# A change to a kernel

A Trainium2 kernel in Tile. Each change is traced through the code before it is run; then its result is given, and at the end why.

## The inputs

From the reference program:

~~~python
D_MODEL = 1024
BATCH = 1
SEQ = 1024
DEPTH = 2
DEC_BATCH = 1
DEC_SEQ = 32
PAST_LEN = 256
CHUNK = 64
N_MIXERS = 2
N_RET_LAYERS = (DEPTH + 1) // 2
N_GLA_LAYERS = DEPTH // 2
RET_HEADS = 4
RET_DK = D_MODEL // RET_HEADS
RET_DV = 2 * D_MODEL // RET_HEADS
RET_QK = RET_HEADS * RET_DK
RET_V = RET_HEADS * RET_DV
ROPE_BASE = 10000.0
GLA_HEADS = 4
GLA_DK = D_MODEL // 2 // GLA_HEADS
GLA_DV = D_MODEL // GLA_HEADS
GLA_QK = GLA_HEADS * GLA_DK
GLA_V = GLA_HEADS * GLA_DV
GLA_GATE_RANK = 16
GLA_TAU = 16.0
D_FF = 2816
CONV_W = 3
EPS = 1e-6
kernel_name = "hybrid_retention_gla_convffn_step"
_drawn_inputs = setup_inputs
def setup_inputs(seed: int = 0) -> dict:
    key = jax.random.key(seed)
    ks = jax.random.split(key, 24)
    nrm = lambda k, shape, s: jax.random.normal(k, shape, dtype=jnp.float32) * s
    D = D_MODEL
    return {
        "x_prompt": nrm(ks[0], (BATCH, SEQ, D), 1.0),
        "x_sample": nrm(ks[1], (DEC_BATCH, DEC_SEQ, D), 1.0),
        "state_ret": nrm(ks[2], (N_RET_LAYERS, DEC_BATCH, RET_HEADS, RET_DK, RET_DV), 0.5),
        "state_gla": nrm(ks[3], (N_GLA_LAYERS, DEC_BATCH, GLA_HEADS, GLA_DK, GLA_DV), 0.5),
        "cache_conv": nrm(ks[4], (DEPTH, DEC_BATCH, CONV_W - 1, 2 * D_FF), 1.0),
        "norm_mix": 1.0 + nrm(ks[5], (DEPTH, D), 0.02),
        "norm_ffn": 1.0 + nrm(ks[6], (DEPTH, D), 0.02),
        "norm_final": 1.0 + nrm(ks[7], (D,), 0.02),
        "ret_w_in": nrm(ks[8], (N_RET_LAYERS, D, 2 * RET_QK + 2 * RET_V), D ** -0.5),
        "ret_gn_g": 1.0 + nrm(ks[9], (N_RET_LAYERS, RET_HEADS, RET_DV), 0.02),
        "ret_w_out": nrm(ks[10], (N_RET_LAYERS, RET_V, D), RET_V ** -0.5),
        "gla_w_in": nrm(ks[11], (N_GLA_LAYERS, D, 2 * GLA_QK + 2 * GLA_V + GLA_GATE_RANK), D ** -0.5),
        "gla_w_a2": nrm(ks[12], (N_GLA_LAYERS, GLA_GATE_RANK, GLA_QK), GLA_GATE_RANK ** -0.5),
        "gla_b_a": nrm(ks[13], (N_GLA_LAYERS, GLA_QK), 0.01),
        "gla_norm_g": 1.0 + nrm(ks[14], (N_GLA_LAYERS, GLA_HEADS, GLA_DV), 0.02),
        "gla_w_out": nrm(ks[15], (N_GLA_LAYERS, GLA_V, D), GLA_V ** -0.5),
        "ffn_w_up": nrm(ks[16], (DEPTH, D, 2 * D_FF), D ** -0.5),
        "ffn_conv_w": nrm(ks[17], (DEPTH, CONV_W, 2 * D_FF), CONV_W ** -0.5),
        "ffn_conv_b": nrm(ks[18], (DEPTH, 2 * D_FF), 0.01),
        "ffn_w_down": nrm(ks[19], (DEPTH, D_FF, D), D_FF ** -0.5),
    }
def setup_inputs(seed=0):
    import zlib
    import numpy as np
    out = dict(_drawn_inputs(seed))
    spreads = {}
    factors = {'norm_final': 2.859,
     'ret_gn_g': 3.52,
     'gla_b_a': 8.0,
     'gla_norm_g': 6.459,
     'ffn_conv_b': 5.482}
    for name, (base, spread) in spreads.items():
        noise = np.random.default_rng([zlib.crc32(name.encode()), seed]).standard_normal(out[name].shape)
        drawn = base * np.exp(spread * noise) if base else spread * noise
        out[name] = __import__('jax').numpy.asarray(drawn.astype(out[name].dtype))
    for name, factor in factors.items():
        out[name] = (out[name] * factor).astype(out[name].dtype)
    return out
~~~

## The kernel

This version passes the check below. Parts that the changes do not touch are left out, as marked.

~~~python
from contextlib import ExitStack
import numpy as np
import concourse.bass as bass
import concourse.tile as tile
from concourse import mybir
from concourse._compat import with_exitstack
F32 = mybir.dt.float32
F32R = mybir.dt.float32r
U32 = mybir.dt.uint32
AF = mybir.ActivationFunctionType
ALU = mybir.AluOpType
PSUM = bass.MemoryType.PSUM
P = 128
D = 1024
KT = 8
TP = 1024
TS = 32
T = TP + TS
PAST = 256
CH = [(0, 352), (352, 352), (704, 352)]
TH = 264
CQ = [(c * TH, TH) for c in range(4)]
CM = [(0, 384), (384, 384), (768, 288)]
RH, RDK, RDV = 4, 256, 512
GH, GDK, GDV = 4, 128, 256
NF = 22
NUP = 44
NS = 16
NPAIR = 4
# ... lines 30 to 35 left out
    c0, n = CM[c]
# ... lines 37 to 44 left out
def trunk_kernel(ctx: ExitStack, tc: tile.TileContext, io):
    nc = tc.nc
    V, S, G, PE = nc.vector, nc.scalar, nc.gpsimd, nc.tensor
    def pool(name, bufs=1, **kw):
        return tc.tile_pool(name=name, bufs=bufs, reuse_waits="tile", **kw)
# ... lines 50 to 53 left out
    def const(name, shape, dt=F32, pl=None):
        t = (pl or cp).tile(shape, dt, tag=name, name=name)
        nc.sync.dma_start(t, io[name])
        return t
    def order(ins, after):
        tc.add_manual_dep(ins.ins, after.ins.name,
                          mybir.DependencyInfo(mybir.DependencyClass.NoSync,
                                               mybir.DependencyReason.DATA),
                          reason="activation tables")
    XA = bp.tile([P, 2 * KT * T], F32R, tag="XA", name="XA")
    xh, xl = [XA[:, j * KT * T:(j + 1) * KT * T].rearrange("p (k t) -> p k t", k=KT) for j in range(2)]
    R = bp.tile([P, T], F32, tag="R", name="R")
    rc = bp.tile([P, 12], F32, tag="rc", name="rc")
    gcol = const("gcol", [P, 5, KT])
# ... lines 68 to 70 left out
    def uid():
        cnt[0] += 1
        return cnt[0]
    def raw_tile(name):
        return wp.tile([P, D], F32, tag="raw", name=name, bufs=3)
    def w_tile(name):
        return wp.tile([P, D], F32R, tag="w", name=name, bufs=10)
    def load_w(src, dst=None, after=None):
        i = uid()
        raw = raw_tile(f"raw{i}")
        nc.sync.dma_start(raw, src)
        hi, lo = dst or (w_tile(f"whi{i}"), w_tile(f"wlo{i}"))
        ins = S.copy(hi, raw), V.tensor_tensor(lo, raw, hi.bitcast(F32), op=ALU.subtract)
        if after is not None:
            for a, b in zip(ins, after):
                order(a, b)
        return hi, lo
    ahead = {}
    def preload(*keys):
        for k in keys:
            ahead[k] = load_w(io[k[0]][k[1:]])
    def weights(*key):
        return ahead.pop(key) if key in ahead else load_w(io[key[0]][key[1:]])
    def proj(ps, w, c0, n):
        hi, lo = w
        for kt in range(KT):
            k = slice(kt * P, kt * P + P)
            rh = xh[:, kt, c0:c0 + n]
            PE.matmul(ps, hi[:, k], rh, start=kt == 0, stop=False)
            PE.matmul(ps, hi[:, k], xl[:, kt, c0:c0 + n], start=False, stop=False)
            mm = PE.matmul(ps, lo[:, k], rh, start=False, stop=kt == KT - 1)
        return mm
    sqb = [2]
    def sumsq(ss, kt, src, n, on_dve=False):
# ... lines 105 to 109 left out
        s_ = ss[kt % len(ss)]
# ... lines 111 to 119 left out
    def split_x(idx, src, kt, c0, n):
        g = gcol[:, idx, kt:kt + 1]
        ins = S.activation(xh[:, kt, c0:c0 + n], src, AF.Copy, scale=g)
        V.scalar_tensor_tensor(xl[:, kt, c0:c0 + n], src, g, xh[:, kt, c0:c0 + n].bitcast(F32),
                               op0=ALU.mult, op1=ALU.subtract)
        return ins
    last_r = [None]
    def rms_a(ss, c, ps, again=False, after=None):
# ... lines 128 to 132 left out
        for m in range(3):
            for s_ in ss:
                mm = PE.matmul(ps[:, m:m + 1], s_[:, m * P:m * P + P], ones[:, 0:1],
# ... lines 136 to 144 left out
        V.tensor_tensor(t_, r_, r_, op=ALU.mult)
        V.scalar_tensor_tensor(t_, t_, -0.5, m_, op0=ALU.mult, op1=ALU.mult)
        V.scalar_tensor_tensor(r_, t_, 1.5, r_, op0=ALU.add, op1=ALU.mult)
# ... lines 148 to 151 left out
    def rms_b(dg, c, ps, copy=True):
        c0, n = CM[c]
        mm = PE.matmul(ps[:, :n], ones, dg.rearrange("p m t -> p (m t)")[:, :n], start=True, stop=True)
# ... lines 155 to 157 left out
    def rms_row(ss, c0, n, ps, after=None, join=False):
# ... lines 159 to 162 left out
        ps = ps[:, :n]
        for j, s_ in enumerate(ss):
            mm = PE.matmul(ps, ones, s_[:, :n], start=j == 0, stop=j == len(ss) - 1)
# ... lines 166 to 173 left out
        V.tensor_tensor(t_, r_, r_, op=ALU.mult)
        V.scalar_tensor_tensor(t_, t_, -0.5, m_, op0=ALU.mult, op1=ALU.mult)
        V.scalar_tensor_tensor(r_, t_, 1.5, r_, op0=ALU.add, op1=ALU.mult)
# ... lines 177 to 183 left out
    def value_rows(ps, w, t0, xs):
        for kt in range(KT):
            hi, lo = w(kt)
            if t0 < TP:
# ... lines 188 to 190 left out
                PE.matmul(ps, xl[:, kt, t0:t0 + P], hi, start=False, stop=kt == KT - 1)
                continue
            if kt:
                PE.matmul(ps[:3 * TS], xs[:, kt, 0:3 * TS], lo, start=False, stop=False)
            PE.matmul(ps, xs[:, kt], hi, start=kt == 0, stop=kt == KT - 1)
            if kt == 0:
                PE.matmul(ps[:3 * TS], xs[:, kt, 0:3 * TS], lo, start=False, stop=False)
    def stack_left(dst, src, scale):
        a, b, c, d = [dst[j:j + TS] for j in range(0, P, TS)]
        S.activation(a, src, AF.Copy, scale=scale)
        V.scalar_tensor_tensor(b, src, scale, a.bitcast(F32), op0=ALU.mult, op1=ALU.subtract)
        S.activation(c, src, AF.Copy, scale=scale)
        S.activation(d, src, AF.Copy, scale=scale)
    def stack_v(dst, ps):
        l = slice(2 * TS, 3 * TS)
        return (S.activation(dst, ps, AF.Copy, scale=rc[:, 8:9]),
                V.scalar_tensor_tensor(dst[l], ps[l], rc[l, 8:9], dst[l].bitcast(F32),
# ... lines 208 to 214 stand in the diff
    gk = []
    def gla_constants(gp):
        ba = gp.tile([P, GH], F32, tag="ba", name="ba")
        smask = gp.tile([P, 384], F32, tag="smask", name="smask")
        dmask = gp.tile([P, P], F32, tag="dmask", name="dmask")
        lmask = gp.tile([P, 4, P // 2], U32, tag="lmask", name="lmask")
        wa = gp.tile([P, KT, 32], F32R, tag="wa", name="wa")
        w2s = gp.tile([96, GH * GDK], F32R, tag="w2s", name="w2s")
        gk.extend([ba, smask, dmask, lmask, wa, w2s])
# ... lines 224 to 227 left out
        war = raw_tile("war")[:, :P].rearrange("p (k a) -> p k a", k=KT)
        nc.sync.dma_start(war, io["w_ga"])
        S.copy(wa[:, :, 0:16], war)
        V.tensor_tensor(wa[:, :, 16:32], war, wa[:, :, 0:16].bitcast(F32), op=ALU.subtract)
        w2r = raw_tile("w2r")[:32, :GH * GDK]
        nc.sync.dma_start(w2r, io["w2s"])
# ... lines 234 to 239 stand in the diff
        nc.sync.dma_start(rg, io["w_dn"][l, p, q])
        nc.sync.dma_start(rv, io["w_dn"][l, p, q + NPAIR])
        a, b = slice(0, 512), slice(512, 1024)
        V.tensor_tensor(rv[:, a], rv[:, a], rv[:, b], op=ALU.add)
        V.tensor_tensor(rg[:, a], rv[:, a], rg[:, a], op=ALU.subtract)
        V.tensor_tensor(rg[:, b], rg[:, b], rg[:, a], op=ALU.subtract)
# ... lines 246 to 266 stand in the diff
            tcs = rk.tile([P, 2, 384], F32, tag="tcs", name=f"tc{i}")
            tsn = rk.tile([P, 2, 384], F32, tag="tsn", name=f"ts{i}")
            cb = cos[:, c0:c0 + n].unsqueeze(1).to_broadcast([P, 2, n])
# ... lines 270 to 280 stand in the diff
            for c, (c0, n) in enumerate(CM):
                xc = xp.tile([P, KT, 384], F32, tag="xc", name=f"xc{c0}")
                step = 2 if c == 0 else 8
                for kt in range(0, KT, step):
                    nc.sync.dma_start(xc[:, kt:kt + step, :n], io["xT"][:, kt:kt + step, c0:c0 + n])
                    if c == 0 and kt in (0, 6):
# ... lines 287 to 296 stand in the diff
                c0, n = CM[c]
                for kt in range(KT):
                    ins = split_x(0, xs[c][:, kt, :n], kt, c0, n)
                while copies:
                    order(copies.pop(), ins)
            def squares(c):
                stage[c] = new_ss(2)
                for kt in range(KT):
                    sumsq(stage[c], kt, xs[c][:, kt, :CM[c][1]], CM[c][1])
            def norm_first(c, after):
                stage[c] = rms_a(stage[c], c, rsm(f"pn{uid()}"), True, after)
            def norm_last(c, after):
                c0, n = CM[c]
# ... lines 310 to 316 stand in the diff
                mm = proj(ps[:, 0, :n], w01[0], c0, n)
# ... lines 318 to 324 stand in the diff
                    splits(c + 1)
                if c:
# ... lines 327 to 342 stand in the diff
            sl = rp.tile([P, 2, RDV], F32R, tag="Sl", name=f"Sl{i}", bufs=2)
# ... lines 344 to 359 stand in the diff
                i = uid()
                t0 = m * P
                L = P if m < 8 else TS
                c, off = m // 3, (m % 3) * P
                qv, kv = qs[c], ks[c]
                samp = m == 8
                li = 1 if samp else 0
                if m == 6:
                    s_in = raw_tile(f"S{i}").rearrange(
                        "p (d e) -> p d e", d=2)
                    nc.sync.dma_start(s_in, io["state_ret"][h].rearrange("(d p) e -> p d e", p=P))
                pss = pp.tile([P, 512], F32, tag="sm", name=f"pss{i}", bufs=2)
# ... lines 372 to 374 left out
                pm = rp.tile([P, P], F32, tag="pm", name=f"pm{i}", bufs=2)
                V.tensor_tensor(pm[:L, :L], pss[:L, :L], rmask[:L, h, :L], op=ALU.mult)
# ... lines 377 to 379 left out
                else:
                    pl = rp.tile([P, P], F32R, tag="pl", name=f"pl{i}", bufs=2)
                    S.copy(ph, pm)
                    V.tensor_tensor(pl, pm, ph.bitcast(F32), op=ALU.subtract)
                pk = pp.tile([P, 2, P], F32, tag="sm", name=f"pk{i}", bufs=2)
# ... lines 385 to 394 left out
                if m == 8:
                    st = s_in
# ... lines 397 to 425 left out
                pu = pp.tile([P, 2, RDV], F32, tag="pj", name=f"pu{i}", bufs=2)
# ... lines 427 to 438 left out
                sn = rp.tile([P, 2, RDV], F32, tag="S", name=f"Sn{i}", bufs=2)
                if cross:
                    V.scalar_tensor_tensor(sn, st, float(GAMMA[h] ** L), pu, op0=ALU.mult, op1=ALU.add)
                else:
                    S.copy(sn, pu)
                st = sn
                if m >= 7:
                    dst = io["o_ret_p"] if m == 7 else io["o_ret_s"]
                    nc.sync.dma_start(dst[h].rearrange("(d p) e -> p d e", p=P), sn)
                bs = rp.tile([P, 6], F32, tag="bs", name=f"bs{i}", bufs=2)
                mv = rp.tile([P, 2], F32, tag="mv", name=f"mv{i}", bufs=2)
                ab = rp.tile([P, 4], F32, tag="ab", name=f"ab{i}", bufs=2)
                V.bn_stats(bs[:L], po[:L])
                V.bn_aggr(mv[:L], bs[:L])
                V.tensor_scalar(ab[:L, 0:1], mv[:L, 1:2], rcol[:L, h, 3:4], EPS,
                                op0=ALU.mult, op1=ALU.add)
                S.activation(ab[:L, 1:2], ab[:L, 0:1], AF.Sqrt)
                V.reciprocal(ab[:L, 1:2], ab[:L, 1:2])
                V.tensor_tensor(ab[:L, 2:3], ab[:L, 1:2], rcol[:L, h, 2:3], op=ALU.mult)
                V.scalar_tensor_tensor(ab[:L, 3:4], mv[:L, 0:1], -1.0, ab[:L, 2:3],
                                       op0=ALU.mult, op1=ALU.mult)
# ... lines 460 to 469 stand in the diff
                    if end:
# ... lines 471 to 477 stand in the diff
                norm(rsm)
        tails.append(norm)
        es.close()
    def gla(closers):
        ba, smask, dmask, lmask, wa, w2s = gk
        es = ExitStack()
        g1 = es.enter_context(pool("g1"))
        pp = es.enter_context(pool("gps", space=PSUM))
        def t384(pl, tag, dt=F32, bufs=2, w=384):
            return pl.tile([P, w], dt, tag=tag, name=f"{tag}_{uid()}", bufs=bufs)
        wq, wk = {}, {}
        def groups_of(c):
            return [(0, 3, P)] if c < 2 else [(0, 2, P), (2, 3, TS)]
        def qk_products(h, c):
            c0, n = CM[c]
# ... lines 493 to 525 left out
        def weigh(h, c, bqk):
            b, q, k = bqk
            c0, n = CM[c]
            X = {}
# ... lines 530 to 561 left out
        def scores(h, c, w):
            q, k, X, qh, ql, kd, eL = w
# ... lines 564 to 609 left out
        wv = {}
# ... lines 611 to 698 left out
            def finish():
                attend(2)
                for m0, m1, L in groups:
                    m_ = ss[:L, m0:m1, 1]
                    r_ = ss[:L, m0:m1, 2]
                    t_ = ss[:L, m0:m1, 3]
                    V.tensor_scalar(m_, ss[:L, m0:m1, 0], 1.0 / GDV, EPS, op0=ALU.mult, op1=ALU.add)
                    expln(t_, m_, AF.Ln)
                    expln(r_, t_, AF.Exp, scale=-0.5)
                    V.tensor_tensor(t_, r_, r_, op=ALU.mult)
                    V.scalar_tensor_tensor(t_, t_, -0.5, m_, op0=ALU.mult, op1=ALU.mult)
                    V.scalar_tensor_tensor(r_, t_, 1.5, r_, op0=ALU.add, op1=ALU.mult)
                    for mi in range(m0, m1):
                        V.tensor_scalar(oraw[:L, mi], oraw[:L, mi], ss[:L, mi, 2:3], None, op0=ALU.mult)
# ... lines 713 to 736 left out
            ps = pp.tile([P, 512], F32, tag="pj", name=f"pa{c0}", bufs=2)
# ... lines 738 to 771 left out
    def run_tails(sm):
        while tails:
            tails.pop()(sm)
    def later(todo, k):
        for _ in range(min(k, len(todo))):
            todo.pop(0)()
    class Down:
# ... lines 779 to 793 left out
        def load(self, c, kt):
            if (c, kt) in self.ops:
                return
            c0, n = self.chunks[c]
            if kt not in self.keep:
                w = load_w(self.wsrc(kt))
            else:
                if kt not in self.kept:
                    self.kept[kt] = load_w(self.wsrc(kt), self.room("kw"))
                w = self.kept[kt]
            hr = self.room("hr")[:, :n]
            nc.sync.dma_start(hr, self.hsrc(kt)[:, c0:c0 + n])
            hh, hl = self.room("hh"), self.room("hl")
            S.copy(hh[:, :n], hr)
            V.tensor_tensor(hl[:, :n], hr, hh[:, :n].bitcast(F32), op=ALU.subtract)
            self.ops[c, kt] = w, (hh, hl)
        def run(self, room, evict, norm_a, norm_b, done, nxt=()):
            self.room = room
            nk, sm, keep = self.nk, self.sm, self.keep
            todo, ss, last = [], None, None
            for c, (c0, n) in enumerate(self.chunks):
# ... lines 815 to 822 left out
                def mm(i, nt):
                    if nt not in ps:
                        ps[nt] = sm("pd")
                    k = slice(nt * P, nt * P + P)
                    w, h = self.ops[c, kts[i]]
# ... lines 828 to 831 left out
                for i, kt in enumerate(kts):
                    self.load(c, kt)
                    if c == len(self.chunks) - 1 and i == nk - 3:
                        preload(*nxt)
                    if prev is None or i > J:
                        for nt in range(KT):
# ... lines 838 to 843 stand in the diff
                        for nt in range(KT - 1):
                            mm(i, nt)
                        if i == J - 1:
                            dg[0] = norm_a(c - 1, prev)
                    else:
                        first = 5 if norm_b else 3
                        for nt in range(first):
                            mm(i, nt)
                        if norm_b:
                            norm_b(c - 1, dg[0])
                        for k in range(J):
                            mm(k, KT - 1)
                        for nt in range(first, KT):
                            mm(i, nt)
# ... lines 858 to 864 stand in the diff
        rooms = [XA[:, o * sz:(o + 1) * sz] for o in range(8)] + [XB[:, o * sz:(o + 1) * sz] for o in range(6)]
        rooms = [r.rearrange("p (j k t) -> p j k t", j=2, k=4) for r in rooms]
        return [dict(zip(ORD, rooms[7 * s:7 * s + 7])) for s in range(2)]
    def x_sums(X, x1, x2):
        lo, hi = slice(0, 4), slice(4, 8)
        b11, b21, b12, b22 = x1[:, lo], x1[:, hi], x2 and x2[:, lo], x2 and x2[:, hi]
        def split(o, v):
            def run():
                S.copy(X[o][:, 0], v)
                V.tensor_tensor(X[o][:, 1], v, X[o][:, 0].bitcast(F32), op=ALU.subtract)
            return run
        def minus(d, a, b):
            return lambda: V.tensor_tensor(d, a, b, op=ALU.subtract)
        if x2 is None:
            return [split(1, b11), split(2, b21)]
# ... lines 880 to 918 stand in the diff
            self.l, self.X, self.sm, self.room, self.early = l, X, sm, room, early
            self.stg = [AR[:, o:o + KT * TH].rearrange("p (k t) -> p k t", k=KT) for o in SX]
            self.out = [AR[:, o:o + 4 * TH] for o in (0, 4 * TH)]
            self.res = [AR[:, o:o + 4 * TH] for o in (8288, 8288 + 4 * TH)]
            self.W, self.todo = {}, []
        def staged(self, p, s, j):
            c0 = CQ[2 * s + j][0]
            nc.sync.dma_start(self.stg[j], scr_h[KT * p:KT * p + KT, :, c0:c0 + TH].rearrange("k p t -> p k t"))
        def operands(self, s):
            X = self.X[s]
            lo, hi = slice(0, 4), slice(4, 8)
            b11, b21, b12, b22 = [x[:, k] for x in self.stg for k in (lo, hi)]
            def split(o, v):
                def run():
                    S.copy(X[o][:, 0], v)
                    V.tensor_tensor(X[o][:, 1], v, X[o][:, 0].bitcast(F32), op=ALU.subtract)
                return run
            def minus(d, a, b):
                return lambda: V.tensor_tensor(d, a, b, op=ALU.subtract)
            self.todo += [split(1, b11), minus(b12, b12, b11), split(2, b21), split(5, b12), minus(b12, b22, b12),
                          split(6, b12), minus(b11, b12, b11), split(7, b11), minus(b21, b12, b21), split(4, b21),
                          split(3, b22)]
        def weights(self, p, q):
# ... lines 942 to 945 left out
            v, rv = w_tile(f"wv{uid()}"), raw_tile(f"rv{uid()}")
# ... lines 947 to 958 left out
        def run(self):
# ... lines 960 to 968 left out
            def snap(b):
                t = self.room("sn")
                S.copy(t, b)
                return t
            def one(u, m):
# ... lines 974 to 980 left out
                def put(j, half, op, t, b):
                    V.tensor_tensor(c[:, j, half * TH:half * TH + TH], t, b, op=op)
# ... lines 983 to 994 left out
            for n, u in enumerate(units):
                p, q, s = u
                order_ = (1, 2, 5, 6, 7, 4) if q == 0 else (1, 2, 6, 5, 7, 4)
                for i, m in enumerate(order_):
# ... lines 999 to 1002 left out
                    if u == (0, 1, 1) and i == 0:
                        while self.todo:
# ... lines 1005 to 1008 left out
                        self.early(i // 2)
                    one(u, m)
                    self.step()
                last = u
            one(last, 3)
    def ffn_up(l, X, todo, fc, sm, nxt, after):
# ... lines 1015 to 1043 stand in the diff
            parts = [(2 + t0, 0, TH)] if t0 + TH <= TP else [(2 + t0, 0, TP - t0), (TP + 4, TP - t0, TS)]
            for d, o, n in parts:
                V.tensor_tensor(u[:, d:d + n], t[:, o:o + n], b[:, o:o + n], op=op)
        def snap(b):
            t = room("sn")
            S.copy(t, b)
            return t
        def product(f, s, i, after):
            m = FIRST.get((f, s), ORD)[i]
            if i == 0:
                unit[f, s] = {}
                if s == 0:
                    u = U[f] = room("u").rearrange("p (j t) -> p j t", j=2)
                    G.memset(u[:, :, 0:2], 0.0)
                    for j in range(2):
                        G.tensor_copy(u[:, j, TP + 2:TP + 4], cc[:, j * NF + f])
# ... lines 1060 to 1075 left out
        seq = [(k, 0, k) for k in range(7 * NF)]
# ... lines 1077 to 1079 left out
        for n, (_, s, k) in enumerate(sorted(seq)):
# ... lines 1081 to 1090 left out
            mm = product(f, s, i, after)
            nxt.step()
            after = None
# ... lines 1094 to 1099 left out
    def second(l, scr, wg, wo, gncol, ntile, nxt):
        last = l == 1
        idx = 2 * l + 1
        es, en = ExitStack(), ExitStack()
        nps[0] = en.enter_context(pool(f"n{l}", side="right"))
        fp = es.enter_context(pool(f"f{l}", side="right"))
        pp = es.enter_context(pool(f"pps{l}", space=PSUM))
        def sm(name):
            return pp.tile([P, 512], F32, tag="ps", name=f"{name}{uid()}", bufs=8)
        gn = fp.tile([P, ntile], F32, tag="gn", name=f"gn{l}")
        nc.sync.dma_start(gn, gncol)
# ... lines 1111 to 1115 left out
        ear = ExitStack()
        AR = ear.enter_context(pool(f"ar{l}", side="right")).tile([P, 10408], F32, tag="AR", name=f"AR{l}")
        def rooms(**rings):
            at = dict.fromkeys(rings, 0)
            def room(name):
                home, offs, size = rings[name]
                o = offs[at[name] % len(offs)]
                at[name] += 1
                return home[:, o:o + size]
            return room
# ... lines 1126 to 1132 stand in the diff
            for c, (c0, n) in enumerate(CH):
                ps = sm("pg")
                proj(ps[:, :n], w, c0, n)
                V.tensor_tensor(sg[:, c0:c0 + n], ps[:, :n], R[:, c0:c0 + n], op=ALU.mult)
            run_tails(sm)
            S.activation(sg, sg, AF.Silu)
            V.scalar_tensor_tensor(sg, o, gn[:, f:f + 1], sg, op0=ALU.mult, op1=ALU.mult)
            nc.sync.dma_start(scr[f], sg)
        down = Down(NF - NS, lambda k: io["w_down"][l, k], lambda k: scr_h[NS + k], CM, scr_x, sm,
                    range(NF - NS), 3)
        with pool(f"xb{l}") as xbp:
            XB = xbp.tile([P, 48 * TH], F32R, tag="XB", name=f"XB{l}")
            X = x_room(XB)
            o = 8 * TH + 6 * D
            rest = rooms(xr=(AR, [0, 16 * TH, 8 * TH], 8 * TH), hr=ring(24 * TH, TH, 4),
                         kw=ring(8 * TH, 2 * D, 3, XB), hh=ring(o, TH, 8, XB), hl=ring(o + 8 * TH, TH, 8, XB))
# ... lines 1149 to 1156 left out
            def norm(c, ss, after=None):
                rms_row(ss, *CQ[c], sm("pn"), after, c < 3)
            first = []
            def done(c, xr):
                c0, n = CQ[c]
                out = []
                for kt in range(KT):
                    def run(kt=kt):
                        a = xr[:, kt]
                        V.scalar_tensor_tensor(a, a, gcol[:, idx, kt:kt + 1], R[:, c0:c0 + n],
                                               op0=ALU.mult, op1=ALU.mult)
# ... lines 1168 to 1173 left out
            d1 = Down(ntile, lambda k: io[wo][k], lambda k: scr[k], CQ, scr_x if l else io["xT"], sm,
                      range(2, 5), 4)
            ss, todo, xr = d1.run(droom, evict, norm, None, done)
            later(todo, len(todo))
            todo = [lambda after: norm(3, ss, after)] + done(3, xr)
# ... lines 1179 to 1182 left out
        def second_room(dp):
            kw = []
            rest = rooms(xr=ring(0, KT * 384, 2), hr=ring(6344, 384, 3), sq=ring(7496, 384, 6))
# ... lines 1186 to 1205 left out
        with pool("db") as dp:
# ... lines 1207 to 1212 left out
            ss, todo, xr = down.run(second_room(dp), evict,
# ... lines 1214 to 1222 left out
    def final_phase(down, room, sm):
# ... lines 1224 to 1239 left out
        def norm(c, ss):
            rms_row(ss, *CM[c], sm("pn"), None, c < 2)
        def scale(c, xr, kt):
            c0, n = CM[c]
            a = xr[:, kt:kt + 2]
            eng = G if c == 2 and kt == 6 else V
            eng.tensor_tensor(a, a, R[:, c0:c0 + n].unsqueeze(1).to_broadcast([P, 2, n]), op=ALU.mult)
            (S if c == 2 and kt % 4 else nc.sync).dma_start(io["o_y"][:, kt:kt + 2, c0:c0 + n], a)
        def done(c, xr):
            return [lambda kt=kt: scale(c, xr, kt) for kt in range(0, KT, 2)]
        ss, todo, xr = down.run(room, evict, norm, None, done)
# ... lines 1251 to 1253 left out
        for kt in (6, 0, 2, 4):
# ... lines 1255 to 1258 left out
def _constants():
# ... lines 1260 to 1266 left out
    rmask = np.zeros((P, RH, P), np.float64)
    rcol = np.zeros((P, RH, 4), np.float64)
# ... lines 1269 to 1283 left out
    sm = np.ones((P, 384), f)
# ... lines 1285 to 1287 left out
def _layout(inp):
# ... lines 1289 to 1302 left out
    qk = ktiles(w[:, :2048])
# ... lines 1304 to 1306 left out
    d["w_rg"] = ktiles(w[:, 4096:])
# ... lines 1308 to 1312 left out
    qk = ktiles(w[:, :1024])
# ... lines 1314 to 1320 left out
    d["w_go"] = asc(a["gla_w_out"][0].reshape(8, P, D))
    d["w_up"] = np.stack([ktiles(a["ffn_w_up"][l]) for l in range(2)])
    wd = a["ffn_w_down"]
    d["w_dn"] = np.stack([np.stack([ktiles(wd[l, D * p:D * p + D]) for p in range(2)]) for l in range(2)])
    d["w_down"] = asc(wd[:, NS * P:].reshape(2, NF - NS, P, D))
# ... lines 1326 to 1330 left out
_OUTS = {
    "o_y": (P, KT, T),
    "o_ret_p": (RH, RDK, RDV),
    "o_ret_s": (RH, RDK, RDV),
    "o_gla_p": (GH, GDK, GDV),
    "o_gla_s": (GH, GDK, GDV),
# ... lines 1337 to 1343 stand in the diff
    nc = _bacc.Bacc("TRN2", target_bir_lowering=False, num_devices=1, dynamic_dma_scratch_size=1024)
    arrays = _layout(inputs)
    io = {}
    for name, a in arrays.items():
        io[name] = nc.dram_tensor(name, a.shape, mybir.dt.from_np(a.dtype), kind="ExternalInput").ap()
    for name, shape in _OUTS.items():
        io[name] = nc.dram_tensor(name, shape, F32, kind="ExternalOutput").ap()
    for name, shape in _SCRATCH.items():
        io[name] = nc.dram_tensor(name, shape, F32, kind="Internal").ap()
# ... lines 1353 to 1355 left out
    y = r["o_y"].transpose(2, 1, 0).reshape(T, D)
# ... lines 1357 to 1367 left out
~~~

## The check

Each version is built for the chip and then run in the instruction-level simulator with its race detector on. The run must end, and the outputs must be finite and agree with the reference within bounds. A version can fail by a data race, a semaphore race, a deadlock, NaN or inf, wrong values, a read of memory that it has not written, or a refusal by the build. The simulator fills memory that was never written with NaN and refuses most reads of bytes that still belong to an earlier tile. Tile gives a tile its slot at its first write; tiles of one tag take their slots in the order in which the code first writes them, while other ready work may be reordered; a deadlock over slots is found when the kernel is built.

## Change 1, to the kernel above

~~~diff
--- before.py
+++ after.py
@@ -208,7 +208,7 @@
                                        op0=ALU.mult, op1=ALU.subtract))
     scr_o = [io["scr_or"], io["scr_og"]]
     scr_x = io["scr_x"]
-    scr_w = io["scr_w"]
+    scr_w, scr_g, scr_qk = io["scr_w"], io["scr_g"], io["scr_qk"]
     ident = cp.tile([P, P], F32, tag="ident", name="ident")
     def ones_ident():
         nc.sync.dma_start(ident, io["ident"])
@@ -234,6 +234,64 @@
         S.copy(w2s[0:32], w2r)
         S.copy(w2s[32:64], w2r)
         V.tensor_tensor(w2s[64:96], w2r, w2s[0:32].bitcast(F32), op=ALU.subtract)
+    ORD = (1, 2, 6, 5, 7, 4, 3)
+    def pair_weights(sa, sb):
+        rg, rv = raw_tile(f"rg{uid()}"), raw_tile(f"rv{uid()}")
+        nc.sync.dma_start(rg, sa)
+        nc.sync.dma_start(rv, sb)
+        a, b = slice(0, 512), slice(512, 1024)
+        def split(src, name):
+            h, l_ = w_tile(f"{name}h{uid()}"), w_tile(f"{name}l{uid()}")
+            S.copy(h, src)
+            V.tensor_tensor(l_, src, h.bitcast(F32), op=ALU.subtract)
+            return h, l_
+        g = split(rg, "wg")
+        V.tensor_tensor(rv[:, a], rv[:, a], rv[:, b], op=ALU.add)
+        V.tensor_tensor(rg[:, a], rv[:, a], rg[:, a], op=ALU.subtract)
+        V.tensor_tensor(rg[:, b], rg[:, b], rg[:, a], op=ALU.subtract)
+        v = w_tile(f"wv{uid()}")
+        S.copy(v[:, a], rv[:, b])
+        V.tensor_tensor(v[:, b], rv[:, b], v[:, a].bitcast(F32), op=ALU.subtract)
+        V.tensor_tensor(rv[:, b], rv[:, b], rg[:, a], op=ALU.subtract)
+        s2 = split(rg, "ws")
+        s1 = split(rv, "wt")
+        return {1: (g[0][:, a], g[1][:, a]), 2: (g[0][:, b], g[1][:, b]),
+                6: (s2[0][:, a], s2[1][:, a]), 3: (s2[0][:, b], s2[1][:, b]),
+                5: (s1[0][:, a], s1[1][:, a]), 7: (s1[0][:, b], s1[1][:, b]),
+                4: (v[:, a], v[:, b])}
+    def seven(m, d, w, x, sm, snap, put, after=None):
+        bank = {1: "a", 6: "a", 7: "a", 2: "b", 4: "b", 5: "c", 3: "c"}[m]
+        if bank not in d:
+            d[bank] = sm("pu")
+        ps = d[bank][:, :TH]
+        wh, wl = w[m]
+        x = x[m]
+        for kt in range(4):
+            k = slice(kt * P, kt * P + P)
+            mm = PE.matmul(ps, wh[:, k], x[:, 0, kt], start=m in (1, 2, 4, 5) and kt == 0, stop=False,
+                           skip_group_check=True)
+            if after is not None and kt == 0:
+                order(mm, after)
+            PE.matmul(ps, wh[:, k], x[:, 1, kt], start=False, stop=False, skip_group_check=True)
+            mm = PE.matmul(ps, wl[:, k], x[:, 0, kt], start=False, stop=kt == 3, skip_group_check=True)
+        if m == 1:
+            d[1] = snap(ps)
+        elif m == 2:
+            put(0, 0, ALU.add, d[1], ps)
+        elif m == 6:
+            d[2] = snap(ps)
+        elif m == 7:
+            d[3] = snap(ps)
+            put(1, 1, ALU.add, d[3], d["c"][:, :TH])
+            if 4 in d:
+                put(1, 0, ALU.subtract, d[3], d["b"][:, :TH])
+        elif m == 4:
+            d[4] = True
+            if 3 in d:
+                put(1, 0, ALU.subtract, d[3], ps)
+        elif m == 3:
+            put(0, 1, ALU.add, d[2], ps)
+        return mm
     def weight_sums_out(l, p, q):
         i = uid()
         rg, rv = raw_tile(f"pg{i}"), raw_tile(f"pv{i}")
@@ -246,21 +304,18 @@
         V.tensor_tensor(rv[:, b], rv[:, b], rg[:, a], op=ALU.subtract)
         nc.sync.dma_start(scr_w[l, p, q, 0], rg)
         nc.sync.dma_start(scr_w[l, p, q, 1], rv)
-    def retention():
+    def seven_order(n):
+        seq = [(k, 0, k) for k in range(7 * n)]
+        seq += [(k + 7.1 if k < 2 else 9.9 + 0.1 * k if k < 7 else max(k + 3.5, 7.3 + 0.6 * k)
+                 if k < 7 * n - 7 else k + 7, 1, k) for k in range(7 * n)]
+        return [(s_,) + divmod(k, 7) for _, s_, k in sorted(seq)]
+    def opening(cs):
         es = ExitStack()
-        pp = es.enter_context(pool("rps", space=PSUM))
+        pp = es.enter_context(pool("ops", space=PSUM))
         rk = es.enter_context(pool("rk"))
-        S.preload_act_table_set("sqrt_and_others")
+        cos, sin = cs
         def rsm(name):
             return pp.tile([P, 512], F32, tag="sm", name=name, bufs=2)
-        def rot_proj(w, c, last_norm=False):
-            c0, n = CM[c]
-            ps = pp.tile([P, 2, 512], F32, tag="pj", name=f"pj{uid()}", bufs=2)
-            for d in range(2):
-                mm = proj(ps[:, d, :n], w[d], c0, n)
-                if last_norm:
-                    (norm_last if d else norm_first)(2, mm)
-            return ps
         def rot(ps, c, j):
             i = uid()
             c0, n = CM[c]
@@ -270,11 +325,10 @@
             sb = sin[:, c0:c0 + n].unsqueeze(1).to_broadcast([P, 2, n])
             V.tensor_tensor(tcs[:, :, :n], ps[:, :, :n], cb, op=ALU.mult)
             V.tensor_tensor(tsn[:, :, :n], ps[:, :, :n], sb, op=ALU.mult)
-            q = (rp if j else rk).tile([P, 2, 384], F32, tag=f"qk{j}", name=f"qk{i}", bufs=3)
-            G.tensor_tensor(q[:, 0, :n], tcs[:, 0, :n], tsn[:, 1, :n], op=ALU.subtract)
-            G.tensor_tensor(q[:, 1, :n], tsn[:, 0, :n], tcs[:, 1, :n], op=ALU.add)
-            return q
-        last_v = [None]
+            q = rk.tile([P, 2, 384], F32, tag="qk", name=f"qk{i}", bufs=2)
+            V.tensor_tensor(q[:, 0, :n], tcs[:, 0, :n], tsn[:, 1, :n], op=ALU.subtract)
+            V.tensor_tensor(q[:, 1, :n], tsn[:, 0, :n], tcs[:, 1, :n], op=ALU.add)
+            nc.sync.dma_start(scr_qk[0, j, :, :, c0:c0 + n].rearrange("d p t -> p d t"), q[:, :, :n])
         xs, w01 = [], []
         sqb[0] = 4
         with pool("x0", bufs=3, side="right") as xp, pool("x0n", side="right") as nps[0]:
@@ -287,10 +341,8 @@
                         w01.append(load_w(io["w_rqk"][0, kt // 6]))
                 xs.append(xc)
             ones_ident()
-            cos = const("cos", [P, T], pl=rk)
-            sin = const("sin", [P, T], pl=rk)
-            rmask = const("rmask", [P, RH, P], pl=rk)
-            rcol = const("rcol", [P, RH, 4], pl=rk)
+            nc.sync.dma_start(cos, io["cos"])
+            nc.sync.dma_start(sin, io["sin"])
             qs0 = []
             stage, copies = {}, []
             def splits(c):
@@ -310,7 +362,7 @@
                 order(rms_b(stage[c], c, rsm(f"pr{uid()}")), after)
                 V.tensor_tensor(cos[:, c0:c0 + n], cos[:, c0:c0 + n], R[:, c0:c0 + n], op=ALU.mult)
                 V.tensor_tensor(sin[:, c0:c0 + n], sin[:, c0:c0 + n], R[:, c0:c0 + n], op=ALU.mult)
-                qs0[c] = rot(qs0[c], c, 0)
+                rot(qs0[c], c, 0)
             splits(0)
             for c, (c0, n) in enumerate(CM):
                 ps = pp.tile([P, 2, 512], F32, tag="pj", name=f"pj{uid()}", bufs=2)
@@ -318,7 +370,7 @@
                 if c:
                     norm_first(c - 1, mm)
                 mm = proj(ps[:, 1, :n], w01[1], c0, n)
-                q = rk.tile([P, 2, 384], F32, tag="qk0", name=f"qk{uid()}", bufs=3)
+                q = rk.tile([P, 2, 384], F32, tag="q0", name=f"q0{uid()}", bufs=3)
                 copies.append(S.copy(q[:, :, :n], ps[:, :, :n]))
                 qs0.append(q)
                 if c < 2:
@@ -327,16 +379,149 @@
                     norm_last(c - 1, mm)
                 squares(c)
             wk = [load_w(io["w_rqk"][0, 2 + d]) for d in range(2)]
-            ahead_k = [(wk, rot_proj(wk, 0, True))]
+            ps = pp.tile([P, 2, 512], F32, tag="pj", name=f"pj{uid()}", bufs=2)
+            c0, n = CM[0]
+            norm_first(2, proj(ps[:, 0, :n], wk[0], c0, n))
+            norm_last(2, proj(ps[:, 1, :n], wk[1], c0, n))
+            rot(ps, 0, 1)
         sqb[0] = 2
+        def rest(steps):
+            for c in (1, 2):
+                c0, n = CM[c]
+                ps = pp.tile([P, 2, 512], F32, tag="pj", name=f"pj{uid()}", bufs=2)
+                for d in range(2):
+                    proj(ps[:, d, :n], wk[d], c0, n)
+                    later(steps, 4)
+                rot(ps, c, 1)
+            es.close()
+        return rest
+    def pairs_phase(cs, xp, finish):
+        es = ExitStack()
+        cos, sin = cs
+        x4 = XA.rearrange("p (j k t) -> p j k t", j=2, k=KT)
+        lo, hi = slice(0, 4), slice(4, 8)
+        sz = KT * TH
+        XS = xp.tile([P, 6 * sz], F32R, tag="XS", name="XS")
+        rooms = [XS[:, o * sz:(o + 1) * sz].rearrange("p (j k t) -> p j k t", j=2, k=4) for o in range(6)]
+        X = []
+        for s in range(2):
+            a, b = [slice(t, t + TH) for t in (CQ[2 * s][0], CQ[2 * s + 1][0])]
+            X.append({1: x4[:, :, lo, a], 2: x4[:, :, hi, a], 3: x4[:, :, hi, b]})
+        for m in (6, 5, 7, 4):
+            X[0][m] = rooms.pop(0)
+        for m in (7, 4):
+            X[1][m] = rooms.pop(0)
+        X[1][6] = x4[:, :, lo, CQ[1][0]:CQ[1][0] + TH]
+        X[1][5] = x4[:, :, lo, CQ[3][0]:CQ[3][0] + TH]
+        sp = es.enter_context(pool("stg", side="right"))
+        steps = []
+        def operands(s):
+            c0 = CQ[2 * s][0]
+            st = sp.tile([P, KT, 2 * TH], F32, tag="st", name=f"st{s}")
+            steps.append(lambda: nc.sync.dma_start(st, io["xT"][:, :, c0:c0 + 2 * TH]))
+            b11, b21, b12, b22 = [st[:, k, j * TH:j * TH + TH] for j in range(2) for k in (lo, hi)]
+            def scale(kt):
+                return lambda: S.activation(st[:, kt], st[:, kt], AF.Copy, scale=gcol[:, 0, kt:kt + 1])
+            def split(o, v):
+                def run():
+                    S.copy(X[s][o][:, 0], v)
+                    V.tensor_tensor(X[s][o][:, 1], v, X[s][o][:, 0].bitcast(F32), op=ALU.subtract)
+                return run
+            def minus(d, a, b):
+                return lambda: V.tensor_tensor(d, a, b, op=ALU.subtract)
+            steps.extend([scale(kt) for kt in range(KT)])
+            steps.extend([minus(b12, b12, b11), minus(b22, b22, b12), split(6, b22), split(5, b12),
+                          minus(b11, b22, b11), split(7, b11), minus(b21, b22, b21), split(4, b21)])
+        operands(0)
+        later(steps, 9)
+        finish(steps)
+        later(steps, len(steps))
+        pp = es.enter_context(pool("pgs", space=PSUM))
+        up = es.enter_context(pool("pgu"))
+        gn = up.tile([P, 16], F32, tag="gn", name="gnr")
+        nc.sync.dma_start(gn, io["rgn"])
+        def sm(name):
+            return pp.tile([P, 512], F32, tag="ps", name=f"{name}{uid()}", bufs=8)
+        def snap(b):
+            t = up.tile([P, TH], F32, tag="sn", name=f"sn{uid()}", bufs=6)
+            S.copy(t, b)
+            return t
+        todo = [("g", i) for i in range(8)]
+        for n, hj in enumerate([(h, j) for h in range(1, RH) for j in range(2)]):
+            todo.insert(2 * n + 1, ("qk",) + hj)
+        W, unit, U = {}, {}, {}
+        def load(f):
+            kind, *key = todo[f]
+            if kind == "g":
+                src = [io["w_rg"][2 * key[0] + j] for j in range(2)]
+            else:
+                src = [io["w_rqk"][key[0], 2 * key[1] + j] for j in range(2)]
+            W[f] = pair_weights(*src)
+        def leave(f, s):
+            kind, *key = todo[f]
+            c0, n = CQ[2 * s][0], 2 * TH
+            u = U.pop((f, s))
+            def wide(row):
+                return row[:, c0:c0 + n].unsqueeze(1).to_broadcast([P, 2, n])
+            if kind == "g":
+                V.tensor_tensor(u, u, wide(R), op=ALU.mult)
+                S.activation(u, u, AF.Silu)
+                for j in range(2):
+                    i = 2 * key[0] + j
+                    S.activation(u[:, j], u[:, j], AF.Copy, scale=gn[:, i:i + 1])
+                i = 2 * key[0]
+                dst = scr_g[i:i + 2, :, c0:c0 + n]
+            else:
+                v = up.tile([P, 2, n], F32, tag="rv", name=f"rot{uid()}")
+                V.tensor_tensor(v, u, wide(sin), op=ALU.mult)
+                V.tensor_tensor(u, u, wide(cos), op=ALU.mult)
+                V.tensor_tensor(u[:, 0], u[:, 0], v[:, 1], op=ALU.subtract)
+                V.tensor_tensor(u[:, 1], u[:, 1], v[:, 0], op=ALU.add)
+                dst = scr_qk[key[0], key[1], :, :, c0:c0 + n]
+            nc.sync.dma_start(dst.rearrange("d p t -> p d t"), u)
+        load(0)
+        for s, f, i in seven_order(len(todo)):
+            m = ORD[i]
+            if s == 0 and i == 2 and f + 1 < len(todo):
+                load(f + 1)
+            if i == 0:
+                unit[f, s] = {}
+                U[f, s] = up.tile([P, 2, 2 * TH], F32, tag="u", name=f"u{uid()}", bufs=3)
+            def put(j, half, op, t, b):
+                V.tensor_tensor(U[f, s][:, j, half * TH:half * TH + TH], t, b, op=op)
+            seven(m, unit[f, s], W[f], X[s], sm, snap, put)
+            if i == 6:
+                leave(f, s)
+            later(steps, 2)
+        es.close()
+    def refill(pl):
+        for j in (1, 3):
+            c0 = CQ[j][0]
+            for kt in (0, 2):
+                st = raw_tile(f"xq{uid()}")[:, :2 * TH].rearrange("p (k t) -> p k t", k=2)
+                nc.sync.dma_start(st, io["xT"][:, kt:kt + 2, c0:c0 + TH])
+                for k in range(2):
+                    split_x(0, st[:, k], kt + k, c0, TH)
+    def retention():
+        S.preload_act_table_set("sqrt_and_others")
+        with pool("cs") as cp_:
+            cs = [cp_.tile([P, T], F32, tag=n, name=n) for n in ("cos", "sin")]
+            finish = opening(cs)
+            with pool("xsum", side="right") as xp:
+                pairs_phase(cs, xp, finish)
+        es = ExitStack()
+        pp = es.enter_context(pool("rps", space=PSUM))
         rp = es.enter_context(pool("rp"))
-        def rotary(h, j):
-            if h == 0:
-                w, ps = ahead_k.pop()
-            else:
-                w = [load_w(io["w_rqk"][h, 2 * j + d], None, (d or j) and last_v[0] or None) for d in range(2)]
-                ps = None
-            return [rot(ps if ps and c == 0 else rot_proj(w, c), c, j) for c in range(3)]
+        rmask = const("rmask", [P, RH, P], pl=rp)
+        rcol = const("rcol", [P, RH, 4], pl=rp)
+        last_v = [None]
+        def rsm(name):
+            return pp.tile([P, 512], F32, tag="sm", name=name, bufs=2)
+        def heads_of(h, j, c):
+            c0, n = CM[c]
+            q = rp.tile([P, 2, 384], F32, tag=f"qk{j}", name=f"qk{uid()}", bufs=3)
+            nc.sync.dma_start(q[:, :, :n], scr_qk[h, j, :, :, c0:c0 + n].rearrange("d p t -> p d t"))
+            return q
         def split_state(st):
             i = uid()
             sh = rp.tile([P, 2, RDV], F32R, tag="Sh", name=f"Sh{i}", bufs=2)
@@ -344,16 +529,16 @@
             S.copy(sh, st)
             V.tensor_tensor(sl, st, sh.bitcast(F32), op=ALU.subtract)
             return sh, sl
+        refill(rp)
         xs = sample_x(rp)
         for h in range(RH):
-            qs = rotary(h, 0) if h else qs0
-            ks = rotary(h, 1)
+            qs, ks = {}, {}
             wv = [load_w(io["w_rv"][h, t]) for t in range(4)]
             st = None
             norm = None
-            if h == RH - 1:
-                preload(("w_rg", 0))
             for m in range(9):
+                if m % 3 == 0:
+                    ks[m // 3], qs[m // 3] = [heads_of(h, j, m // 3) for j in (1, 0)]
                 if 1 <= m <= 4:
                     j = 4 * h + m - 1
                     weight_sums_out(j // 8, j // 4 % 2, j % 4)
@@ -460,10 +645,14 @@
                 end = samp and h == RH - 1
                 if end:
                     on = w_tile(f"on{i}").bitcast(F32)
+                    sg = w_tile(f"sg{i}").bitcast(F32)[:, :RDV]
                 else:
                     on = rp.tile([P, RDV], F32, tag="on", name=f"on{i}", bufs=2)
+                    sg = rp.tile([P, RDV], F32, tag="sg", name=f"sg{i}", bufs=3)
+                sg = sg.rearrange("p (e t) -> p e t", e=4)
+                nc.sync.dma_start(sg[:, :, :L], scr_g[4 * h:4 * h + 4, :, t0:t0 + L].rearrange("e p t -> p e t"))
                 S.activation(on[:L, :RDV], po[:L], AF.Identity, scale=ab[:L, 2:3], bias=ab[:L, 3:4])
-                def norm(sm, i=i, on=on, L=L, t0=t0, h=h, end=end):
+                def norm(sm, i=i, on=on, sg=sg, L=L, t0=t0, h=h, end=end):
                     pt = sm(f"pt{i}").rearrange("p (e t) -> p e t", e=4)
                     for e in range(4):
                         PE.transpose(pt[:, e, :L], on[:L, e * P:e * P + P], ident[:L, :L])
@@ -471,7 +660,7 @@
                         ot = on[:, RDV:].rearrange("p (e t) -> p e t", e=4)
                     else:
                         ot = rp.tile([P, 4, P], F32, tag="ot", name=f"ot{i}", bufs=2)
-                    S.copy(ot[:, :, :L], pt[:, :, :L])
+                    V.tensor_tensor(ot[:, :, :L], pt[:, :, :L], sg[:, :, :L], op=ALU.mult)
                     nc.sync.dma_start(scr_o[0][4 * h:4 * h + 4, :, t0:t0 + L].rearrange("e p t -> p e t"),
                                       ot[:, :, :L])
             if h < RH - 1:
@@ -838,6 +1027,8 @@
                             mm(i, nt)
                             if i == nk - 1:
                                 evict(c, nt, xr[:, nt], ps[nt][:, :n], ss)
+                        if c == 0 and i == 0:
+                            run_tails(lambda name: sm(name))
                         later(todo, 3 if nk > 8 else 6)
                         continue
                     if i < J:
@@ -858,7 +1049,6 @@
                         todo.extend(done(c - 1, last))
                 last = xr
             return ss, todo, xr
-    ORD = (1, 2, 6, 5, 7, 4, 3)
     FIRST = {(0, 1): (1, 2, 5, 6, 7, 4, 3), (1, 0): (1, 2, 6, 4, 5, 7, 3)}
     def x_room(XB):
         sz = 8 * TH
@@ -880,39 +1070,6 @@
         return ([minus(b12, b12, b11), split(5, b12)],
                 [split(3, b22), minus(b22, b22, b12), split(6, b22),
                  minus(b11, b22, b11), split(7, b11), minus(b21, b22, b21), split(4, b21)])
-    def seven(m, d, w, x, sm, snap, put, after=None):
-        bank = {1: "a", 6: "a", 7: "a", 2: "b", 4: "b", 5: "c", 3: "c"}[m]
-        if bank not in d:
-            d[bank] = sm("pu")
-        ps = d[bank][:, :TH]
-        wh, wl = w[m]
-        x = x[m]
-        for kt in range(4):
-            k = slice(kt * P, kt * P + P)
-            mm = PE.matmul(ps, wh[:, k], x[:, 0, kt], start=m in (1, 2, 4, 5) and kt == 0, stop=False,
-                           skip_group_check=True)
-            if after is not None and kt == 0:
-                order(mm, after)
-            PE.matmul(ps, wh[:, k], x[:, 1, kt], start=False, stop=False, skip_group_check=True)
-            mm = PE.matmul(ps, wl[:, k], x[:, 0, kt], start=False, stop=kt == 3, skip_group_check=True)
-        if m == 1:
-            d[1] = snap(ps)
-        elif m == 2:
-            put(0, 0, ALU.add, d[1], ps)
-        elif m == 6:
-            d[2] = snap(ps)
-        elif m == 7:
-            d[3] = snap(ps)
-            put(1, 1, ALU.add, d[3], d["c"][:, :TH])
-            if 4 in d:
-                put(1, 0, ALU.subtract, d[3], d["b"][:, :TH])
-        elif m == 4:
-            d[4] = True
-            if 3 in d:
-                put(1, 0, ALU.subtract, d[3], ps)
-        elif m == 3:
-            put(0, 1, ALU.add, d[2], ps)
-        return mm
     SX = (2 * (T + 2), 2 * (T + 2) + KT * TH)
     class Pieces:
         def __init__(self, l, X, AR, sm, room, early):
@@ -1015,29 +1172,7 @@
         cw, cc, cst, room = fc
         W, U, unit = {}, {}, {}
         def weight_sums(f):
-            rg, rv = raw_tile(f"rg{uid()}"), raw_tile(f"rv{uid()}")
-            nc.sync.dma_start(rg, io["w_up"][l, f])
-            nc.sync.dma_start(rv, io["w_up"][l, NF + f])
-            a, b = slice(0, 512), slice(512, 1024)
-            def split(src, name):
-                h, l_ = w_tile(f"{name}h{uid()}"), w_tile(f"{name}l{uid()}")
-                S.copy(h, src)
-                V.tensor_tensor(l_, src, h.bitcast(F32), op=ALU.subtract)
-                return h, l_
-            g = split(rg, "wg")
-            V.tensor_tensor(rv[:, a], rv[:, a], rv[:, b], op=ALU.add)
-            V.tensor_tensor(rg[:, a], rv[:, a], rg[:, a], op=ALU.subtract)
-            V.tensor_tensor(rg[:, b], rg[:, b], rg[:, a], op=ALU.subtract)
-            v = w_tile(f"wv{uid()}")
-            S.copy(v[:, a], rv[:, b])
-            V.tensor_tensor(v[:, b], rv[:, b], v[:, a].bitcast(F32), op=ALU.subtract)
-            V.tensor_tensor(rv[:, b], rv[:, b], rg[:, a], op=ALU.subtract)
-            s2 = split(rg, "ws")
-            s1 = split(rv, "wt")
-            W[f] = {1: (g[0][:, a], g[1][:, a]), 2: (g[0][:, b], g[1][:, b]),
-                    6: (s2[0][:, a], s2[1][:, a]), 3: (s2[0][:, b], s2[1][:, b]),
-                    5: (s1[0][:, a], s1[1][:, a]), 7: (s1[0][:, b], s1[1][:, b]),
-                    4: (v[:, a], v[:, b])}
+            W[f] = pair_weights(io["w_up"][l, f], io["w_up"][l, NF + f])
         def put(f, j, s, half, op, t, b):
             u = U[f][:, j]
             t0 = (2 * s + half) * TH
@@ -1126,7 +1261,7 @@
         def ring(o, size, bufs, home=AR):
             return home, [o + i * size for i in range(bufs)], size
         gt = rooms(o=ring(0, T, 3), sg=ring(3 * T, T, 3))
-        for f in range(ntile):
+        for f in range(ntile if l else 0):
             w = weights(wg, f)
             o, sg = gt("o"), gt("sg")
             nc.sync.dma_start(o, scr[f])
@@ -1337,7 +1472,7 @@
     "o_conv": (2, P, NUP, 4),
 }
 _SCRATCH = {"scr_or": (16, P, T), "scr_og": (8, P, T), "scr_h": (NF, P, T), "scr_x": (P, KT, T),
-            "scr_w": (2, 2, NPAIR, 2, P, D)}
+            "scr_w": (2, 2, NPAIR, 2, P, D), "scr_g": (16, P, T), "scr_qk": (RH, 2, 2, P, T)}
 def kernel(**inputs):
     import concourse.bacc as _bacc
     from concourse.bass_utils import run_bass_kernel_spmd as _run
~~~

### Trace

**Step 1. Hunks in order.**
- 208: names `scr_g` and `scr_qk`.
- 234: adds `ORD`, `pair_weights` (tags raw, w) and `seven` (banks a, b, c), moved here.
- 246: adds `seven_order` and `opening` with pools ops and rk. `rot` now stores to `scr_qk[0, j]`.
- 270, 287, 310, 318: the rotation moves to VectorE, cos/sin become caller tiles, and the tag becomes q0.
- 327: adds `rest`, `pairs_phase` (XS, stg, pgs, pgu), `refill`, a new `retention` and `heads_of`.
- 344: calls `refill` and loads q/k per chunk.
- 460, 471: `sg` is loaded and multiplied into the tail.
- 838: the tail runs inside `Down.run`.
- 858, 880, 1015: moved definitions.
- 1126: the gate loop is skipped for l = 0.
- 1337: two scratch tensors.

**Step 2. Names and scratch.** `scr_g` is (16, P, T) and `scr_qk` is (RH, 2, 2, P, T). `leave` writes `scr_g[i:i + 2, :, c0:c0 + n]` with i = 0, 2, ..., 14 and c0 = 0, 528, each 528 wide: all 16 rows, all 1056 columns. For q/k, `todo` holds h = 1..3 with j = 0, 1; head 0 comes from `rot` over the three CM chunks for j = 0 (`norm_last`) and for j = 1 (`rot(ps, 0, 1)`, then `rest` for c = 1, 2). Every slice that `heads_of` reads has a writer, provided the products behind it are right. `rgn` comes from `_layout`, whose lines are left out.

**Step 3. Opening.** Tag q0 has 3 bufs and three chunks, each kept until its `rot`. cos and sin are scaled by R in `norm_last` for c = 0, 1, 2 before `leave` reads them. The VectorE subtract has both inputs in tiles starting at partition 0, so the quadrant hazard does not arise. `es.close()` in `rest` releases rk and ops before pgs asks for 8 banks, which is all the PSUM there is.

**Step 4. Operand map.** `XS` holds 6 rooms of 2112 fp32, 50,688 bytes. For s = 0, rooms 0 to 3 go to m = 6, 5, 7, 4. For s = 1, rooms 4 and 5 go to m = 7, 4. The map adds `X[1][6] = x4[:, :, lo, 264:528]` and `X[1][5] = x4[:, :, lo, 792:1056]`. Do these destroy a live operand? X[0] uses lo/hi of 0:264 and hi of 264:528; X[1] uses lo/hi of 528:792 and hi of 792:1056. The two lo blocks are free, and `refill` redoes j = 1, 3 for kt = 0, 1, 2, 3. The placement itself is sound.

**Step 5. Who writes the rooms?** The only writer is `split(o, v)` inside `operands(s)`, through `S.copy(X[s][o][:, 0], v)` and the VectorE subtract. `operands(0)` appends 1 DMA, 8 scales and 8 sum/split steps, 17 in all. `later(steps, 9)` runs the DMA and the scales. `finish(steps)` calls `later(steps, 4)` four times, room for 16, so the remaining 8 all run. Then `later(steps, len(steps))` finds nothing.

The algebra for s = 0 is consistent. b12 becomes b12-b11, b22 becomes b22-b12 (old), and room 6 takes b22 after `minus(b22, b22, b12)`, where b12 is already b12-b11. That gives b22-b12+b11, the Winograd sum; 5 takes b12-b11, 7 takes b22-b12 and 4 takes b21 minus the sum, up to the sign used in `put`.

**Step 6. And for s = 1?** Is there a call `operands(1)`? After `finish(steps)` the lines run `later(steps, len(steps))`, `pp = ...`, `up`, `gn`, `sm`, `snap`, `todo`, `load`, `leave`, `load(0)`, and then the loop. None calls `operands` again. The loop ends each trip with `later(steps, 2)`, but `steps` is empty on every trip. The whole body of `pairs_phase` is printed, so no left-out line can make the call; `x_sums` and `Pieces.operands` belong to the FFN.

**Step 7. The loop's reads.** `seven_order(14)` gives s = 0 at 0, 1, 2, ..., and s = 1 at 7.1, 8.1, 10.1, 10.2, 10.3, 10.4, 10.5 for unit 0.
- Trip (1, 0, 0): m = 1, real x, fine.
- Trip (1, 0, 1): m = 2, fine.
- Trip (1, 0, 2): m = 6 reads lo 264:528, still plain scaled x: finite, wrong.
- Trip (1, 0, 3): m = 5 reads lo 792:1056, also plain x: finite, wrong.
- Trip (1, 0, 4): m = 7 reads XS room 4, columns 8448 to 10559, which nothing wrote.
- Trip (1, 0, 5): m = 4 reads room 5, likewise unwritten.

The XS tile gets its slot at the first split for s = 0, so the slot exists, but those bytes have no writer. The pool xsum opens on the right side after x0 has closed. The bytes therefore are either fresh, filled with NaN, or remain from the closed pool's tiles. Both are reads the check refuses, and no order of the work supplies a writer.

**Step 8. Slots of tag w.** `pair_weights` takes 7 tiles of 10. Unit 1's wth needs a third slot freed by unit 0. Trip (0, 1, 3) at time 10 is m = 5 and wants wth, while unit 0's wv is last read by s = 1, m = 4, at 10.4. Is that a cycle? The m = 4 matmuls use bank b, already opened by m = 2, and need no new tile. Other ready work may go ahead, so wv is released. The first matmul into unit 1's bank c needs only wth, which lets unit 0's s = 1 bank c open afterwards and release the slot for wtl. No cycle appears.

**Step 9. Banks.** Bank a is used by 1, 6 and 7, with start only for m = 1. 6 and 7 accumulate after `snap`, as the sums need. Bank b has start at 2 and at 4, after `put` has read it. Bank c has start at 5 and 3 accumulates. The Trainium skill's PSUM page says `first_mm` clears written bits over the whole bank, and each group owns its bank, so this is sound.

**Step 10. Tails.** For h = 3, m = 8 `sg` is a w tile, loaded before use. The tail writes `scr_o[0][12:16, :, 1024:1056]`. The load before `run_tails` at c = 0 reads columns 0:264, disjoint, and c = 3 comes later. The skipped gate loop for l = 0 is replaced by `pt * sg`, where sg already holds silu and gn. This holds, apart from the bad gate data.

**Step 11. Forecast.** The certain fault is the missing preparation of the second pair's operands. On every schedule m = 7 for s = 1 reads XS bytes with no writer. The wrong finite values of m = 6 and m = 5 would be seen only at the output comparison, and NaN in outputs is a consequence of the same read. The possible slot deadlock closed. A read of unwritten memory is forecast first.

Verdict before the run: it reads memory that it has not written, or goes out of bounds (chance of passing: 3 in 100).

### Result

The version read memory that it had not written, or went out of bounds.

~~~text
RuntimeError: Attempt to read data for sbuf tensor XS_546 (id: 74) accessed memory that's potentially conflicting with
  - xc384_107 (line 336, id: 21)
~~~

## Trying a fix

Steps 5 to 7 found it: `XS_546` is the tile of six rooms, and rooms 4 and 5 lack a writer. `xc384_107`, id 21, is the opening's earlier chunk tile whose bytes they still hold. The repair must queue `operands(1)` after the first drain, for the loop's `later(steps, 2)`.

~~~diff
--- before.py
+++ after.py
@@ -437,4 +437,5 @@
         finish(steps)
         later(steps, len(steps))
+        operands(1)
         pp = es.enter_context(pool("pgs", space=PSUM))
         up = es.enter_context(pool("pgu"))
~~~

Seventeen steps are queued, two per trip. Nine trips, through (1, 0, 0), emit all of them, before m = 6 of the second pair. The overwritten lo blocks were last needed by `rest`, and `refill` restores them. The second `st` reuses one slot after the first is drained, so space does not grow. What remains is a fault hidden in the later phases, or accuracy of the newly paired products; neither looks likely. Chance of passing: 87 in 100.

The patched version passed the check.

The pass confirms that the missing `operands(1)` was the fault and that no other failure stood behind it in this check; a chip did not run it. The patch cures it: the steps now give both rooms, and the two rewritten lo blocks, their sums, with no order added and nothing of the change given up. The message names `XS_546` but neither room, so "whose bytes they still hold" is settled for neither singly. The call could also stand just before the loop.

## Why change 1 failed

The deciding rule is that most reads of bytes of an earlier tile are refused until the new tile has written them. It comes from the check, not from the chip. Before the change there was no `XS`: the gates, q and k were products of the plain `xh` and `xl`, which are written whole.

A chip would be harmed (not run): m = 7 and m = 4 would multiply leftovers, and m = 6 and m = 5 unsummed x, so the second pair of column blocks would be wrong in q and k of heads 1 to 3, and in the gates except the block that m = 1 and m = 2 alone form.

The trace in hindsight. Step 6 decided it, with steps 5 and 7. The recounts hold: 50,688 bytes, columns 8448 to 10559, keys 7.1 to 10.5, seven w tiles of ten.

Step 5 is false in one place and loose in another. "b22 becomes b22-b12 (old)": it becomes b22-b12+b11, as the same step then says. "4 takes b21 minus the sum" has the sign reversed, which the step leaves open with "up to the sign": `minus(b21, b22, b21)` gives the sum minus b21.

Step 7 left fresh NaN or leftover bytes open; the message settles leftovers for the read that stopped the run. Step 8 relied on the scheduler moving ready work; the patched version, with the same order of w tiles, shows no deadlock. The wrong m = 6 and m = 5 operands shared the cause and are gone from the patched version. Step 2 rested on unseen lines for `rgn`.

To carry over. When a change prepares operands through a queue of deferred steps, check for each index of the operand table that a call fills the queue for it and that its steps drain before the first product that reads it.
